# A change to a kernel

A Trainium2 kernel in raw Bass. Each change is traced through the code before it is run; then its result is given, and at the end why.

## The inputs

From the reference program:

~~~python
D_MODEL = 1024
BATCH = 1
SEQ = 128
DEPTH = 2
DEC_BATCH = 1
DEC_SEQ = 512
PAST_LEN = 128
GRID_W = 64
N_MIXERS = 2
RET_HEADS = 4
RET_DK = 256
RET_DV = 512
RET_CHUNK = 128
MLA_HEADS = 8
MLA_Q_RANK = 512
MLA_KV_RANK = 256
MLA_NOPE = 128
MLA_ROPE = 64
MLA_V = 128
ROPE_BASE = 10000.0
ATTN_BLOCK = 128
N_EXPERTS = 16
N_GROUPS = 4
EXPERTS_PER_GROUP = N_EXPERTS // N_GROUPS
TOP_K = 2
GROUP_SCORE_K = 2
EXPERT_FF = 256
EPS = 1e-6
kernel_name = "hybrid_retention_mla_moe_diffusion_step"
F32 = jnp.float32
~~~

The reference program's inputs, by name, type and shape:

~~~text
x_prompt: float32 [1, 128, 1024]
x_sample: float32 [1, 512, 1024]
state_ret_fwd: float32 [1, 1, 4, 256, 512]
state_ret_bwd: float32 [1, 1, 4, 256, 512]
cache_mla_ckv: float32 [1, 1, 128, 256]
cache_mla_kpe: float32 [1, 1, 128, 64]
c: float32 [1, 1024]
c_ctx: float32 [1024]
w_ada: float32 [2, 1024, 6144]
b_ada: float32 [2, 6144]
norm1: float32 [2, 1024]
norm2: float32 [2, 1024]
norm_final: float32 [1024]
ret_w_in: float32 [1, 1024, 8192]
ret_decay: float32 [1, 2, 4]
ret_gn: float32 [1, 2, 2048]
ret_w_out: float32 [1, 2048, 1024]
mla_w_in: float32 [1, 1024, 832]
mla_q_norm: float32 [1, 512]
mla_kv_norm: float32 [1, 256]
mla_w_uq: float32 [1, 512, 1536]
mla_w_uk: float32 [1, 256, 8, 128]
mla_w_uv: float32 [1, 256, 8, 128]
mla_w_o: float32 [1, 1024, 1024]
w_router: float32 [1024, 16]
router_bias: float32 [16]
moe_w_gate: float32 [2, 16, 1024, 256]
moe_w_up: float32 [2, 16, 1024, 256]
moe_w_down: float32 [2, 16, 256, 1024]
~~~

## The kernel

This version passes the check below. Parts that the changes do not touch are left out, as marked.

~~~python
from contextlib import ExitStack
import numpy as np
import concourse.bass as bass
from concourse import mybir
F32 = mybir.dt.float32
I32 = mybir.dt.int32
ALU = mybir.AluOpType
ACT = mybir.ActivationFunctionType
AX = mybir.AxisListType
P = 128
D = 1024
KT = D // P
TS = 512
T = 640
NT = T // P
PT = NT - 1
EPS = 1e-6
RH, DK, DV = 4, 256, 512
# ... lines 19 to 27 left out
NSS = len(STATES)
SLICES_LOOP = {4: 0, 5: 1, 6: 2, 8: 3}
SLICES_FIRST = {4: 4, 5: 5, 6: 6, 7: 7}
# ... lines 31 to 37 stand in the diff
BANK_OF = {"P1": 1, "P2": 1, "P6": 2, "P7": 2, "P5": 0, "P3": 0, "P4": 3, "PR": 3}
ADDS = {name: i + 1 for i, name in enumerate(("T1", "T2", "T3", "T4", "u2", "u3", "C22", "C21", "C12"))}
COPIES = {"p1": 1, "PR": 2, "C11": 3}
# ... lines 41 to 44 left out
GBANK = {"P1_0": 1, "P2_0": 1, "P5_0": 1, "P3_0": 1, "P1_1": 0, "P2_1": 0, "P5_1": 0, "P3_1": 0, "PR_0": 3, "PR_1": 2,
# ... lines 46 to 50 left out
T_BANK = {0: (4, 6, 0, 2, 4), 2: (0, 0, 0, 0, 0)}
# ... lines 52 to 59 left out
def gate_prod(h, name):
    return h * 32 + (17 + GPROD.index(name))
def gate_add(h, name):
    return h * 32 + (23 + GADDS.index(name))
def gate_copy(h, name):
    return h * 18 + (7 + GCOPIES.index(name))
def slices_done(h):
    return h * 4 + 4
class Count:
    def __init__(self, step=1):
        self.step, self.base, self.n = step, 0, 0
    def next(self, k=1):
# ... lines 72 to 76 left out
        self.start, self.per, self.first = self.base + self.n * self.step, per, first
# ... lines 78 to 81 left out
class Step:
    def __init__(self, reg, per, u):
# ... lines 84 to 87 left out
        self.half = reg * (per // 2) + u // 2
# ... lines 89 to 93 left out
class Chain:
    def __init__(self, eng, sem):
        self.eng, self.sem, self.c = eng, sem, Count()
    def link(self, ins):
        ins.then_inc(self.sem, 1)
        self.eng.wait_ge(self.sem, self.c.next())
def build(nc, a, out):
    ctx = ExitStack()
    with ctx:
# ... lines 103 to 105 left out
        def S(name):
            if name not in sems:
                sems[name] = ctx.enter_context(nc.semaphore(name))
            return sems[name]
        x = sb("x", [P, NT, D])
        wr = sb("wr", [P, 5 * 4096 + KT * T])
        arena = sb("arena", [P, ARENA])
        ident = sb("ident", [P, P])
        ones = sb("ones", [P, P])
        before = sb("before", [P, P])
        vraw = sb("vraw", [P, P])
        vraw2 = sb("vraw2", [20, P])
        vt1 = sb("vt1", [P, P])
        vt2 = sb("vt2", [P, 20])
        mod = sb("mod", [P, 2, 48, 2])
        mod_rows = sb("mod_rows", [96, P])
        a1 = sb("a1", [P, 2, 8, 2])
# ... lines 123 to 136 left out
        half = sb("half", [P, 1])
# ... lines 138 to 142 left out
        ss = sb("ss", [P, 8])
        rs = sb("rs", [P, 8])
# ... lines 145 to 165 left out
        PSUM = ctx.enter_context(nc.psum_tensor("banks", [P, 8, 512], F32))
        bank = [PSUM[:, i, :] for i in range(8)]
        def banks(b, n):
            return PSUM[:, b:b + n, :].rearrange("p b n -> p (b n)")
# ... lines 170 to 183 left out
        R = carve([("mask", 1024), ("qdec", 1024), ("q", 1280), ("k", 1280), ("v", 2560), ("sg", 1024),
# ... lines 185 to 226 left out
        GBUF = {"C22_0": yy[:, 2, :], "C22_1": yy[:, 3, :], "C11_0": yy[:, 0, :], "C11_1": yy[:, 1, :],
# ... lines 228 to 237 left out
        M = carve([("rows", 6144), ("rt", 1200), ("h2", 2048), ("xg", 2048), ("xgT", 2048),
# ... lines 239 to 263 left out
        A = carve([("wq", 3072), ("wk", 512), ("kT", 1536), ("qT", 1280), ("qpe", 1280), ("P", 1280), ("PT", 1280),
# ... lines 265 to 282 left out
        xn = [R["y"][:, 0:2048].rearrange("p (b d) -> p b d", b=2), A["xn"].rearrange("p (b d) -> p b d", b=2)]
        junk = {0: R["v"][:, 0:D], 1: wr[:, 12288:12288 + D], 2: A["cqT"][:, 0:D], 3: wr[:, 16896:16896 + D], 4: M["h2"][:, D:2 * D]}
# ... lines 285 to 316 left out
        def mod_rows_out(eng, l):
            eng.wait_ge(S("set_a"), 22 + l)
            eng.dma_start(mrow[l].rearrange("m c p -> (m c) p"), mod_rows[:]).then_inc(S(f"rows_out{l}"), 16)
            eng.wait_ge(S(f"rows_out{l}"), 16)
        def tile_cols(t):
            return slice(t * P, (t + 1) * P)
# ... lines 323 to 329 left out
        def overflow(eng, l):
# ... lines 331 to 334 left out
            kind = {nc.gpsimd: "pool", nc.tensor: "pe", nc.scalar: "act", nc.vector: "dve"}
            who = [v for k, v in kind.items() if k is eng][0]
            with eng.If(r > BLK):
# ... lines 338 to 355 left out
                with eng.Fori(0, NE) as e:
                    with eng.Fori(0, nb) as b:
# ... lines 358 to 378 left out
                        if who == "pe":
# ... lines 380 to 385 left out
                            for k in range(KT):
                                mm = nc.tensor.matmul(bank[2], xgT[:, 0, k, :], gu[:, k].rearrange("p g f -> p (g f)"),
                                                      start=(k == 0), stop=(k == KT - 1))
                            mm.then_inc(S(f"ov_pe{l}"), 1)
                            eng.wait_ge(S(f"ov_ev{l}"), n * 4 + 2)
                            for j in range(2):
                                mm = nc.tensor.transpose(bank[3][:, tile_cols(j)], gact[:, 0, tile_cols(j)], ident[:])
# ... lines 393 to 402 left out
                        if who == "dve":
                            eng.wait_ge(S(f"ov_pe{l}"), n * 4 + 1)
                            nc.vector.tensor_copy(xgT[:, 0].rearrange("p k n -> p (k n)"), banks(0, 2)).then_inc(S(f"ov_ev{l}"), 1)
# ... lines 406 to 420 left out
                            nc.vector.tensor_tensor(ysb[:, 0, :], banks(4, 2), gate2, ALU.mult).then_inc(S(f"ov_ev{l}"), 1)
# ... lines 422 to 426 left out
        def _(sp):
# ... lines 428 to 434 left out
            def load(s, dst, src):
                sp.dma_start(dst, src).then_inc(S(f"ring_full{s}"), 16)
            def load_chunk(l, c, s):
                load(s, ring8(s), w_ada[l][:, :, c * 512:(c + 1) * 512])
# ... lines 439 to 451 stand in the diff
                    sp.wait_ge(S("ada_done"), slices_done(h) - 1)
                    sp.wait_ge(S("st_mm"), gate_prod(h, "P6_1") - 32)
                for off in (0, RH * DK):
                    at = off + h * DK
                    dst = ring8(0)[:, :, 0:DK] if off == 0 else ring8(0)[:, :, DK:2 * DK]
                    src = w_ret[:, :, at:at + DK] if first else w_ret[:, :, bass.ds(at, DK)]
                    load(0, dst, src)
# ... lines 459 to 493 left out
            sp.dma_start(w_rt[:, 0:KT * NE].rearrange("p (k e) -> p k e", k=KT), a["w_router"].rearrange("(k p) e -> p k e", p=P)).then_inc(S("misc_in"), 16)
# ... lines 495 to 545 left out
            def x_back(l):
# ... lines 547 to 549 left out
                for t in range(NT):
                    sp.dma_start(x[:, t, :], acc[l][t * P:(t + 1) * P, :]).then_inc(S(f"x_back{t}"), 16)
# ... lines 552 to 588 left out
            x_back(1)
# ... lines 590 to 597 left out
        def _(pool):
            g = nc.gpsimd
            g.memset(ident[:], 0.0).then_inc(S("gset"), 1)
            g.memset(ones[:], 1.0).then_inc(S("gset"), 1)
            g.memset(before[:], 1.0).then_inc(S("gset"), 1)
            g.memset(half[:], -0.5).then_inc(S("gset"), 1)
            g.memset(epsc[:], EPS).then_inc(S("gset"), 1)
            pool.wait_ge(S("gset"), 5)
            g.affine_select(out=ident[:], in_=ident[:], compare_op=ALU.not_equal, fill=1.0, base=0,
# ... lines 607 to 609 left out
            for j, (st, base, cm) in enumerate(((1, 0, -1), (-1, 0, 1), (1, 1, 0), (-1, P, 0))):
# ... lines 611 to 630 left out
            pool.wait_ge(S("set_a"), 10)
            mf, mb = mask[:, 0:4, :], mask[:, 4:8, :]
            g.affine_select(out=mf, in_=mf, compare_op=ALU.is_ge, fill=0.0, base=0,
                            pattern=[[0, 4], [1, P]], channel_multiplier=-1).then_inc(S("gset"), 1)
            g.affine_select(out=mb, in_=mb, compare_op=ALU.is_ge, fill=0.0, base=0,
# ... lines 636 to 645 stand in the diff
            def head(h, per):
                def qdec_mul(u):
                    t, r = STEPS[u + 2]
                    pool.wait_ge(S("set_a"), 18)
# ... lines 650 to 657 left out
                    g.tensor_tensor(qd[:, u % 2], qT[:, :, tile_cols(t)], c.unsqueeze(1).to_broadcast([P, 2, P]),
# ... lines 659 to 661 left out
                for i in range(10):
                    pool.wait_ge(S("stats"), h * 10 + i + 1)
                    ch.link(g.tensor_tensor(rv[:, i % 2:i % 2 + 1], mv[:, i % 2, 1:2], epsc[:], ALU.add))
                    g.tensor_tensor(rv[:, i % 2:i % 2 + 1], rv[:, i % 2:i % 2 + 1], half[:], ALU.pow)\
# ... lines 666 to 672 left out
            with pool.Fori(1, RH) as h:
                ch.c.enter(h, 1, 10)
                head(h, 10)
            ch.c.leave(RH)
            def moe(l):
                n = 2 * l + 1
                rstd(n)
# ... lines 680 to 710 left out
            rstd(2)
            for t in range(NT):
# ... lines 713 to 715 left out
                ch.link(g.tensor_scalar(rv[:, 0:1], ss[:, 6:7], 1.0 / QR, EPS, ALU.mult, ALU.add))
                ch.link(g.tensor_scalar(rv[:, 1:2], ss[:, 7:8], 1.0 / KVR, EPS, ALU.mult, ALU.add))
                g.tensor_tensor(rv[:, 0:1], rv[:, 0:1], half[:], ALU.pow).then_inc(S("lat_rstd"), 1)
                g.tensor_tensor(rv[:, 1:2], rv[:, 1:2], half[:], ALU.pow).then_inc(S("lat_rstd"), 1)
            moe(1)
            rstd(4)
        @block.tensor
        def _(pe):
            mmul, tpose = nc.tensor.matmul, nc.tensor.transpose
            full = [Count(16) for _ in range(5)]
            pe.wait_ge(S("vec_in"), 112)
# ... lines 727 to 737 stand in the diff
                        k = 2 * g + i
                        mm = mmul(bank[j % 4][32 * g:32 * g + 32, :], cond[:, 2 * k:2 * k + 32], ring8(s)[:, k, :],
                                  start=(i == 0), stop=(i == 1), tile_position=(0, 32 * g))
                mm.then_inc(S("proj_done"), 1)
            def slice_of(b, q, s):
                pe.wait_ge(S(f"ring_full{s}"), full[s].next())
                for i in range(2):
                    k = 2 * q + i
                    for g in range(4):
                        mm = mmul(bank[b][32 * g:32 * g + 32, :], cond[:, 2 * k:2 * k + 32], ring2(s)[:, i, g * 512:g * 512 + 512],
                                  start=(k == 0), stop=(k == KT - 1), tile_position=(0, 32 * g))
                mm.then_inc(S("ada_done"), 1)
            def panel_T(b, panels_before):
                pe.wait_ge(S("ada_act"), panels_before * 2 + 1)
                for m in range(4):
                    mm = tpose(bank[b][:, tile_cols(m)], stage[:, tile_cols(m)], ident[:])
                mm.then_inc(S("ada_T"), 1)
            def chunk_sum(part, j):
                pre_bank_free(j)
                pe.wait_ge(S("proj_evac"), part + 1)
                for m in range(4):
                    mm = mmul(bank[j % 4][:, 2 * m:2 * m + 2], stage[:, tile_cols(m)], pick2, start=True, stop=True)
                mm.then_inc(S("proj_done"), 1)
            def norm_T(n, src, tiles=range(NT)):
                reuse = 4 if n == 0 else 1
                for t in tiles:
                    pe.wait_ge(S("used"), n * NT + t + 1)
                    if t >= reuse:
                        pe.wait_ge(S("hTa"), n * NT + t - reuse + 1)
                        pe.wait_ge(S("hTd"), n * NT + t - reuse + 1)
                    for k in range(KT):
                        mm = tpose(banks(T_BANK[n][t], 2)[:, tile_cols(k)], src[:, t % 2, tile_cols(k)], ident[:])
                    mm.then_inc(S("tr"), 1)
            def h2_T(l, t):
                n = 2 * l + 1
                pe.wait_ge(S("h2_ready"), l * NT + t + 1)
                if t:
                    pe.wait_ge(S("hTa"), n * NT + t)
                    pe.wait_ge(S("hTd"), n * NT + t)
                for k in range(KT):
                    mm = tpose(banks(0, 2)[:, tile_cols(k)], h2b[:, t % 4, tile_cols(k)], ident[:])
                mm.then_inc(S("tr"), 1)
            def router(l, t):
                n = 2 * l + 1
                pe.wait_ge(S("hTa"), n * NT + t + 1)
                pe.wait_ge(S("hTd"), n * NT + t + 1)
                if t:
                    router_sum(l, t - 1)
                elif l == 0:
                    pe.wait_ge(S("ada_act"), 10)
                for i in range(2):
                    for g in range(4):
                        k = 2 * g + i
                        mm = mmul(bank[ST_BANK[l]][32 * g:32 * g + 32, 0:P], w_rt[:, NE * k:NE * k + 32], h2T[:, t % 2, k, :],
                                  start=(i == 0), stop=(i == 1), tile_position=(0, 32 * g))
                mm.then_inc(S("router_mm"), 1)
            def router_sum(l, t):
                pe.wait_ge(S("rt_copied"), l * (NT + 1) + t + 1)
                mmul(bank[R_BANK[l]][:, t * NE:(t + 1) * NE], s_T[:, tile_cols(t)], pick16, start=True, stop=True)\
# ... lines 797 to 812 stand in the diff
                        pe.wait_ge(S("ln_done"), h * 10)
                        pe.wait_ge(S("kd_ready"), h * NSS)
                        pe.wait_ge(S("set_a"), 22)
                    elif t == 1:
# ... lines 817 to 819 left out
                    for j in range(4):
                        mm = tpose(bank[4 + t % 2][:, tile_cols(j)], yy[:, t, tile_cols(j)], ident[:])
                    mm.then_inc(S("yt_done"), 1)
                y_T(0)
                for t in range(NT):
# ... lines 825 to 830 left out
                    for hf in range(2):
                        if t:
                            pe.wait_ge(S("op_evac"), h * 10 - 10 + 2 * t + hf - 1)
                        for j in range(4):
                            mm = mmul(bank[6 + hf][:], yT[:, t % 2, j, :],
# ... lines 836 to 846 left out
            def products(h, f, slot):
                first = isinstance(h, int)
                B = w_blocks(f, slot)
                def product(name, start):
                    dst = bank[BANK_OF[name]]
                    x_, w_ = X[X_OF[name]], B[W_OF[name]]
                    for r in range(2):
                        for k in range(4):
                            lhs = w_[:, k, r, :] if f == 0 else x_[:, k, r * P:r * P + P]
                            rhs = x_[:, k, :] if f == 0 else w_[:, k, :]
                            mm = mmul(dst[:, r * 256:r * 256 + 256], lhs, rhs, start=(start and r == 0 and k == 0),
# ... lines 858 to 861 left out
                elif not first:
                    pe.wait_ge(S("st_d"), h * 32 + 4)
# ... lines 864 to 869 stand in the diff
                        for k in range(KT):
                            mm = mmul(bank[3][:, tile_cols(j)], w[:, k, tile_cols(j)], hT[:, k, TS:T], start=(k == 0), stop=(k == KT - 1))
                else:
                    for k in range(KT):
                        mm = mmul(bank[3][:], hT[:, k, TS:T], ring8(slot)[:, k, :], start=(k == 0), stop=(k == KT - 1))
# ... lines 875 to 888 left out
            def gate_product(h, name):
                W = gate_w(isinstance(h, int))
                p, tile = name.split("_")
# ... lines 892 to 894 left out
                elif name == "P1_1":
                    pe.wait_ge(S("st_d"), add_no(h, 1, "C12"))
                elif name == "PR_1":
                    pe.wait_ge(S("ring_full3"), full[3].next())
                elif p == "P2":
                    pe.wait_ge(S("st_a"), gate_copy(h, "p1_" + tile))
                elif name == "P6_0":
                    pe.wait_ge(S("st_a"), gate_copy(h, "PR_1"))
                    pe.wait_ge(S("st_d"), gate_add(h, "T2"))
                elif p == "P7":
                    pe.wait_ge(S("st_d"), gate_add(h, "u2_" + tile))
                elif name == "P6_1":
                    pe.wait_ge(S("st_d"), gate_add(h, "u3_0"))
                elif p == "P5":
                    pe.wait_ge(S("st_a"), gate_copy(h, "C11_" + tile))
                elif name == "P4_1":
                    pe.wait_ge(S("st_a"), gate_copy(h, "PR_0"))
                    pe.wait_ge(S("st_d"), gate_add(h, "T4"))
                elif p == "P3":
                    pe.wait_ge(S("st_d"), gate_add(h, "C22_" + tile))
                elif name == "P4_0":
                    pe.wait_ge(S("st_d"), gate_add(h, "C21_1"))
                dst = bank[GBANK[name]]
                if p == "PR":
                    for k in range(KT):
                        mm = mmul(dst, hT[:, k, TS:T], ring8(2 + int(tile))[:, k, :], start=(k == 0), stop=(k == KT - 1))
# ... lines 921 to 926 left out
            def head(h):
# ... lines 928 to 967 left out
                for i, (t, r) in enumerate(STEPS):
# ... lines 969 to 971 left out
                    mm = mmul(bank[5][:], attm[:, r, t, :], vv[:, t, :], start=True, stop=not latent)
                    if latent:
# ... lines 974 to 978 left out
                        for j in range(2):
                            mm = mmul(bank[5][:], qd[:, u % 2, j, :], St[:, r, j, :], start=False, stop=(j == 1))
                    mm.then_inc(S("o_done"), 1)
                    if u >= 0:
# ... lines 983 to 987 left out
                        for j in range(2):
                            mm = mmul(bank[6 + j][:], kd[:, u % 2, tile_cols(j)], vv[:, STATES[u][0], :], start=True, stop=True)
# ... lines 990 to 992 left out
                    for name in AFTER_STEP.get(i, ()):
# ... lines 994 to 1004 left out
            def rows_T(l):
                pe.wait_ge(S("modB"), l + 1)
                tpose(bank[4][0:96, 0:P], mod[:, l].rearrange("p m c -> p (m c)"), ident[:]).then_inc(S("rows_T"), 1)
# ... lines 1008 to 1015 left out
            for f in full:
                f.leave(RH)
# ... lines 1018 to 1026 stand in the diff
                if l == 0:
                    pe.wait_ge(S("op_evac"), 10 * RH)
                idle_products(IDLE_BANK[l], 8)
# ... lines 1030 to 1032 left out
                idle_products(IDLE_BANK[l], 20)
# ... lines 1034 to 1036 left out
                mmul(bank[5][:, 0:NT * NE], before[:], flat, start=True, stop=False)
                for j in range(NT - 1):
                    mmul(bank[5][:, (j + 1) * NE:NT * NE], ones[:],
                         msk[:, j:j + 1, :].to_broadcast([P, NT - 1 - j, NE]), start=False, stop=(j == NT - 2))
                mmul(bank[5][:, NT * NE:2 * NT * NE], ones[:], flat, start=True, stop=True).then_inc(S("rank_done"), 1)
                idle_products(IDLE_BANK[l], 8)
                pe.wait_ge(S("onehot"), l + 1)
                for q in range(2 * NT):
                    g = q % 4
                    mm = mmul(bank[6][32 * g:32 * g + 32, P:2 * P], sent[:, q].rearrange("p o e -> p (o e)"), onehot[:, q, :],
# ... lines 1047 to 1049 left out
                mmul(bank[6][:, 0:32], sums_T, pick32[:], start=True, stop=True).then_inc(S("ids_mm"), 1)
                def gathered_T(e):
                    pe.wait_ge(S(f"gath{e.par}"), l * 128 + e.half * 16 + 16)
                    pe.wait_ge(S("xa"), l * NE + e.n)
                    pe.wait_ge(S("xd"), l * NE + e.n)
                    for k in range(KT):
                        mm = tpose(banks(0, 2)[:, tile_cols(k)], xg[:, e.par, tile_cols(k)], ident[:])
                    mm.then_inc(S("tr_done"), 1)
                def gate_up(e):
# ... lines 1059 to 1062 left out
                    for k in range(KT):
                        mm = mmul(bank[2][:], xgT[:, e.par, k, :], expert_w(e.buf)[0][:, k].rearrange("p g f -> p (g f)"),
                                  start=(k == 0), stop=(k == KT - 1))
                    mm.then_inc(S("gu_done"), 1)
                def act_T(e):
                    pe.wait_ge(S("act"), l * NE + e.n + 1)
                    pe.wait_ge(S("actT"), l * NE + e.n)
                    for j in range(2):
                        mm = tpose(bank[3][:, tile_cols(j)], gact[:, e.par, tile_cols(j)], ident[:])
# ... lines 1072 to 1112 left out
            def lat_T(t):
# ... lines 1114 to 1127 left out
                tpose(bank[b0 + 1][:, tile_cols(2)], kp, ident[:]).then_inc(S("lat_tr"), 1)
            def latent(t):
                pe.wait_ge(S("hTa"), 2 * NT + t + 1)
                pe.wait_ge(S("hTd"), 2 * NT + t + 1)
# ... lines 1132 to 1244 left out
            def o_T(t):
# ... lines 1246 to 1248 left out
                for k in range(KT):
                    mm = tpose(banks(2, 2)[:, tile_cols(k)], o_all[:, t, tile_cols(k)], ident[:])
                mm.then_inc(S("o_tr"), 1)
            o_T(0)
            for t in range(NT):
# ... lines 1254 to 1257 left out
                for hf in range(2):
                    if t:
                        pe.wait_ge(S("mo_evac"), 2 * t + hf - 1)
                    for k in range(KT):
                        mm = mmul(bank[4 + hf][:], oTb[:, t % 2, k, :], w_o[:, k, hf * 512:hf * 512 + 512],
                                  start=(k == 0), stop=(k == KT - 1))
# ... lines 1264 to 1270 left out
        def _(act):
            A_ = nc.scalar.activation
            ch = Chain(act, S("act_step"))
            act.wait_ge(S("vec_in"), 112)
            ch.link(A_(lg[:], lg[:], ACT.Exp))
            ch.link(A_(lg[:], lg[:], ACT.Copy, scale=-1.0))
            act.wait_ge(S("gset"), 20)
            A_(cdec[:], lg[:], ACT.Exp, scale=float(P)).then_inc(S("set_a"), 1)
            for r in range(2):
                ch.link(A_(lgk[:, 4 * r:4 * r + 4], lg[:, 4 * r:4 * r + 4], ACT.Copy, scale=pf[:, r:r + 1]))
            A_(kdec[:], lgk[:], ACT.Exp).then_inc(S("set_a"), 1)
            for r in range(2):
                ch.link(A_(dist[:, r, :], dist[:, r, :], ACT.Relu))
            for c in range(8):
                A_(mask[:, c, :], dist[:, c // 4, :], ACT.Exp, scale=lg[:, c:c + 1]).then_inc(S("set_a"), 1)
            for c in range(8):
                A_(qdec[:, c, :], dist[:, 2 + c // 4, :], ACT.Exp, scale=lg[:, c:c + 1]).then_inc(S("set_a"), 1)
            act.wait_ge(S("rows_T"), 1)
            A_(cond[:, 0:16].rearrange("p (k c) -> p c k", c=2), bank[7][:, 112:128].rearrange("p (c k) -> p c k", c=2), ACT.Silu)\
                .then_inc(S("set_a"), 1)
# ... lines 1291 to 1299 stand in the diff
                else:
                    act.wait_ge(S("x_add"), 10 * RH + (n // 2 - 1) * NT + t + 1)
                if t:
                    act.wait_ge(S("sq"), n * NT + t)
                A_(junk[n], x[:, t, :], ACT.Square, accum_out=ss[:, t:t + 1]).then_inc(S("sq"), 1)
            def chunk_stage(n):
                act.wait_ge(S("proj_done"), n + 1)
                A_(stage[:], bank[n % 4], ACT.Copy).then_inc(S("proj_evac"), 1)
            def chunk_evac(c, n):
# ... lines 1309 to 1319 stand in the diff
            def panel_evac(b, l, panel, panels_before):
                act.wait_ge(S("ada_T"), panels_before + 1)
# ... lines 1322 to 1333 stand in the diff
                ins.then_inc(S("hTa"), 1)
            def h2_evac(l, t):
                act.wait_ge(S("tr"), (2 * l + 1) * NT + t + 1)
                if t >= 2:
                    act.wait_ge(S("router_mm"), l * NT + t - 1)
                A_(h2T[:, t % 2, 0:4, :].rearrange("p k n -> p (k n)"), bank[0], ACT.Copy).then_inc(S("hTa"), 1)
# ... lines 1340 to 1350 stand in the diff
                    act.wait_ge(S("op_done"), h * 10 - 10 + 2 * t - 2)
                A_(yT[:, t % 2].rearrange("p j n -> p (j n)"), bank[4 + t % 2], ACT.Copy).then_inc(S("yt_evac"), 1)
            def product_copies(h, f):
# ... lines 1354 to 1358 left out
                if f == 0:
                    dst, src = qk4[:, :, :, TS:T], bank[3].rearrange("p (c j n) -> p c j n", c=2, j=2)
                else:
                    dst, src = vv[:, PT, :], bank[3]
                A_(dst, src, ACT.Copy).then_inc(S("st_a"), 1)
                act.wait_ge(S("st_mm"), prod_no(h, f, "P2"))
                A_(result(f, 0, 0), pair(bank[BANK_OF["P2"]]), ACT.Copy).then_inc(S("st_a"), 1)
            def gate_silu(h, name):
                p, tile = name.split("_")
                if p in ("PR", "C11"):
                    src = name if p == "PR" else "P2_" + tile
                    act.wait_ge(S("st_mm"), gate_prod(h, src))
                    A_(GBUF[name], bank[GBANK[src]], ACT.Silu).then_inc(S("st_a"), 1)
# ... lines 1372 to 1374 left out
            def head(h):
                first = isinstance(h, int)
                product_copies(h, 0)
                if first:
                    act.wait_ge(S("set_a"), 10)
                    act.wait_ge(S("set_a"), 18)
# ... lines 1381 to 1409 left out
            def rows_evac(l):
# ... lines 1411 to 1413 left out
                A_(mod_rows[:], bank[4][0:96, 0:P], ACT.Copy).then_inc(S("set_a"), 1)
# ... lines 1415 to 1465 left out
            def normalise(t):
                act.wait_ge(S("rstd"), 2 * NT + t + 1)
                if t >= 2:
                    act.wait_ge(S("tr"), 2 * NT + t - 1)
                A_(xn[1][:, t % 2, :], x[:, t, :], ACT.Copy, scale=rs[:, t:t + 1]).then_inc(S("used"), 1)
# ... lines 1471 to 1475 left out
            def lat_squares(t):
# ... lines 1477 to 1481 left out
                A_(lat_junk[:, 0:512], bank[b0], ACT.Square, accum_out=ss[:, 6:7]).then_inc(S("lat_sq"), 1)
                A_(lat_junk[:, 512:768], bank[b0 + 1][:, 0:256], ACT.Square, accum_out=ss[:, 7:8]).then_inc(S("lat_sq"), 1)
# ... lines 1484 to 1507 left out
            def expo(h, t):
# ... lines 1509 to 1513 left out
                A_(pr[:, gp, 0:w], banks(2 * (t % 2), 2)[:, 0:w], ACT.Exp, bias=nmx[:, gp:gp + 1], scale=SCALE,
                   accum_out=sm_sum[:, t:t + 1]).then_inc(S("ex_done"), 1)
            def probT_evac(h, t):
# ... lines 1517 to 1521 left out
                A_(prT[:, gp].rearrange("p k n -> p (k n)")[:, 0:w], banks(4, 2)[:, 0:w], ACT.Copy).then_inc(S("pt_a"), 1)
# ... lines 1523 to 1546 left out
            for t in range(NT):
                square(3, t)
# ... lines 1549 to 1555 left out
            for t in range(NT):
                square(4, t)
        @block.vector
        def _(dve):
            v = nc.vector
# ... lines 1561 to 1566 stand in the diff
                v.scalar_tensor_tensor(out=a1[:, l], in0=mod[:, l, 8:16, :], scalar=1.0,
                                       in1=cols2(vt1[:, 96 + 8 * l:104 + 8 * l], 8), op0=ALU.add, op1=ALU.mult)\
                    .then_inc(S("modA"), 1)
            def mod_rest(l, lo):
                if lo < 48:
                    m = mod[:, l, lo:48, :]
                    ch.link(v.tensor_tensor(m, m, cols2(vt1[:, 48 * l + lo:48 * l + 48], 48 - lo), ALU.add))
# ... lines 1574 to 1593 stand in the diff
                    dve.wait_ge(S("rows_in"), 96 * l + 96)
                dve.wait_ge(S("rstd"), n * NT + t + 1)
                if t >= 4:
                    dve.wait_ge(S("tr"), n * NT + t - 3)
                    dve.wait_ge(S("h2_first"), 16 * l + 16)
                hb = h2b[:, t % 4, :]
                v.scalar_tensor_tensor(out=hb, in0=x[:, t, :], scalar=rs[:, t:t + 1], in1=rows[:, 0, c, :],
                                       op0=ALU.mult, op1=ALU.mult).then_inc(S("used"), 1)
                dve.wait_ge(S("used"), n * NT + t + 1)
                v.tensor_tensor(hb, hb, rows[:, 1, c, :], ALU.add).then_inc(S("h2_ready"), 1)
            def h2_evac(l, t):
                dve.wait_ge(S("tr"), (2 * l + 1) * NT + t + 1)
                if t >= 2:
                    dve.wait_ge(S("router_mm"), l * NT + t - 1)
                v.tensor_copy(h2T[:, t % 2, 4:8, :].rearrange("p k n -> p (k n)"), bank[1]).then_inc(S("hTd"), 1)
            dve.wait_ge(S("gset"), 20)
            v.memset(cond[:, 16:46], 0.0).then_inc(S("pick2_set"), 1)
# ... lines 1611 to 1625 stand in the diff
                    for hf in range(2):
                        n = h * 10 + (2 * t + hf - 10)
                        dve.wait_ge(S("op_done"), n + 1)
# ... lines 1629 to 1636 left out
                            h2_evac(0, t - 1)
                        h2_rows(0, t)
            def x_sums():
# ... lines 1640 to 1647 stand in the diff
                        dve.wait_ge(S("st_d"), 2)
                    v.tensor_tensor(X[name], X[p_], X[q_], op).then_inc(S("st_d"), 1)
            def product_sums(h, f, slot):
# ... lines 1651 to 1677 left out
            def head(h):
# ... lines 1679 to 1702 left out
                def weight_sum(name):
                    if name == "T1":
                        dve.wait_ge(S("st_mm"), gate_prod(h, "PR_0"))
                        ins = v.tensor_tensor(g_b11, g_b12, g_b11, ALU.subtract)
                    elif name == "T2":
                        dve.wait_ge(S("st_d"), gate_add(h, "T1"))
                        ins = v.tensor_tensor(t2, g_b22, g_b11, ALU.subtract)
                    elif name == "T3":
                        dve.wait_ge(S("st_mm"), gate_prod(h, "PR_1"))
                        ins = v.tensor_tensor(g_b12, g_b22, g_b12, ALU.subtract)
                    else:
                        dve.wait_ge(S("st_d"), gate_add(h, "T2"))
                        dve.wait_ge(S("st_mm"), gate_prod(h, "P2_1"))
                        ins = v.tensor_tensor(g_b21, t2, g_b21, ALU.subtract)
                    ins.then_inc(S("st_d"), 1)
                def gate_sum(name):
                    c, tile = name.split("_")
                    made = {"u2": "P6", "u3": "P7", "C22": "P5", "C21": "P4", "C12": "P3"}[c] + "_" + tile
                    dve.wait_ge(S("st_mm"), gate_prod(h, made))
                    src, dst = bank[GBANK[made]], GBUF[name]
                    if c in ("u2", "u3"):
                        dve.wait_ge(S("st_a"), gate_copy(h, "p1_" + tile))
                        ins = v.tensor_tensor(dst, src, GBUF["p1_" + tile], ALU.add)
                    elif c == "C22":
                        dve.wait_ge(S("st_d"), gate_add(h, "u3_" + tile))
                        ins = v.tensor_tensor(dst, src, GBUF["u3_" + tile], ALU.add)
                    elif c == "C21":
                        dve.wait_ge(S("st_d"), gate_add(h, "C22_" + tile))
                        ins = v.scalar_tensor_tensor(out=dst, in0=src, scalar=-1.0, in1=dst, op0=ALU.mult, op1=ALU.add)
                    else:
                        dve.wait_ge(S("st_d"), gate_add(h, "u2_" + tile))
                        ins = v.tensor_tensor(dst, src, dst, ALU.add)
# ... lines 1735 to 1743 left out
                for i, (t, r) in enumerate(STEPS):
# ... lines 1745 to 1748 left out
                    if i >= 2:
# ... lines 1750 to 1754 left out
                        else:
                            ins = v.scalar_tensor_tensor(out=s, in0=s, scalar=col(cdec, r), in1=banks(6, 2),
# ... lines 1757 to 1784 left out
            dve.wait_ge(S("set_a"), 2)
# ... lines 1786 to 1797 left out
            def moe(l):
# ... lines 1799 to 1888 left out
                def gate2_rows(e):
                    kind = is_prompt[:, e.n:e.n + 1] if isinstance(e.n, int) else is_prompt[:, bass.ds(e.n, 1)]
# ... lines 1891 to 1893 left out
                def y_evac(e):
                    dve.wait_ge(S("down_done"), l * NE + e.n + 1)
                    dve.wait_ge(S("gate2_set"), l * NE + e.n + 1)
                    if not (isinstance(e.n, int) and e.n < 2):
                        dve.wait_ge(S(f"y_out{e.par}"), l * (112 if e.par else 128) + e.half * 16)
                    v.tensor_tensor(ysb[:, e.par, :], banks(4 + 2 * e.par, 2), gate2, ALU.mult).then_inc(S("yd"), 1)
# ... lines 1900 to 1922 left out
                for t in range(NT):
                    dve.wait_ge(S(f"x_back{t}"), 32 + 16 * l)
                    dve.wait_ge(S("op_done"), 10 * RH + l * NT + t + 1)
                    v.tensor_tensor(x[:, t, :], x[:, t, :], banks((4, 6, 2, 4, 6)[t], 2), ALU.add).then_inc(S("x_add"), 1)
# ... lines 1927 to 1932 left out
            def final(t):
                if t == 0:
                    dve.wait_ge(S("misc_in"), 64)
                dve.wait_ge(S("rstd"), 4 * NT + t + 1)
# ... lines 1937 to 1941 left out
            def latent(t):
# ... lines 1943 to 1952 left out
                for o in range(2):
                    ins = v.tensor_tensor(m[:, :, o, :], kp[:, :, 1 - o, :], sn[:, :, o, :], ALU.mult)
# ... lines 1955 to 1957 left out
                for o in range(2):
                    ins = v.tensor_tensor(swap(kr[:, t % 2, 64:128])[:, :, 1 - o, :], swap(kro[:, 0:64])[:, :, o, :],
# ... lines 1960 to 1983 left out
            def head_evac(h):
                p = h % 2
                def rotate(dst, src, cols):
                    for j in range(2):
                        rows_of = slice(64 * j, 64 * j + 64)
                        for g in range(2):
                            ins = v.tensor_tensor(dst[64 * g:64 * g + 64, j], src[rows_of], CS[rows_of, g, cols], ALU.mult)
# ... lines 1991 to 2103 left out
~~~

## The check

Each version is built for the chip and then run in the instruction-level simulator with its race detector on. The run must end, and the outputs must be finite and agree with the reference within bounds. A version can fail by a data race, a semaphore race, a deadlock, NaN or inf, wrong values, a read of memory that it has not written, or a refusal by the build. The simulator fills memory that was never written with NaN and refuses most reads of bytes that still belong to an earlier tile.

## Change 1, to the kernel above

~~~diff
--- before.py
+++ after.py
@@ -31,7 +31,9 @@
 SLOTS_FIRST = [0, 1, 0, 1, 0, 1, 0, 1]
 SLOTS_LOOP = [1, 0, 1, 1]
 PRE_CHUNKS = 4
-PRE_ORDER = [(kind, c) for c in range(PRE_CHUNKS) for kind in ("part", "sum")]
+PRE_CHUNK_ORDER = (0, 2, 1, 3)
+PRE_ORDER = [(kind, c) for c in PRE_CHUNK_ORDER for kind in ("part", "sum")]
+FIRST_TILES = (0, 1, 4, 2, 3)
 PRE_SLOTS = (2, 3, 4, 1)
 PRE = len(PRE_ORDER)
 PROD = {name: i + 1 for i, name in enumerate(("P1", "PR", "P2", "P6", "P5", "P7", "P4", "P3"))}
@@ -439,13 +441,11 @@
             def load_slice(l, panel, k, s):
                 cols = slice(panel * 2048, panel * 2048 + 2048) if isinstance(panel, int) else bass.ds(panel * 2048, 2048)
                 load(s, ring2(s), w_ada[l][:, 2 * k:2 * k + 2, cols])
-            load_chunk(0, 0, PRE_SLOTS[0])
-            load_chunk(0, 1, PRE_SLOTS[1])
-            load_chunk(0, 2, PRE_SLOTS[2])
-            load_chunk(0, 3, PRE_SLOTS[3])
-            for t in range(NT):
+            for t in FIRST_TILES:
                 src = a["x_prompt"][0] if t == PT else a["x_sample"][0, ORDER[t] * P:(ORDER[t] + 1) * P, :]
                 sp.dma_start(x[:, t, :], src).then_inc(S(f"x_back{t}"), 16)
+            for c in PRE_CHUNK_ORDER:
+                load_chunk(0, c, PRE_SLOTS[c])
             def head_loads(h):
                 first = isinstance(h, int)
                 if not first:
@@ -636,10 +636,10 @@
                             pattern=[[0, 4], [-1, P]], channel_multiplier=1).then_inc(S("gset"), 1)
             ch = Chain(pool, S("pool_step"))
             def rstd(n):
-                for t in range(NT):
-                    pool.wait_ge(S("sq"), n * NT + t + 1)
+                for i, t in enumerate(FIRST_TILES if n == 0 else range(NT)):
+                    pool.wait_ge(S("sq"), n * NT + i + 1)
                     if n:
-                        pool.wait_ge(S("used"), n * NT - NT + t + 1)
+                        pool.wait_ge(S("used"), n * NT - NT + i + 1)
                     ch.link(g.tensor_scalar(rs[:, t:t + 1], ss[:, t:t + 1], 1.0 / D, EPS, ALU.mult, ALU.add))
                     g.tensor_tensor(rs[:, t:t + 1], rs[:, t:t + 1], half[:], ALU.pow).then_inc(S("rstd"), 1)
             rstd(0)
@@ -727,11 +727,15 @@
             pe.wait_ge(S("gset"), 20)
             tpose(bank[7][:, 0:P], vraw[:], ident[:])
             tpose(bank[7][:, P:P + 20], vraw2[:], ident[0:20, 0:20]).then_inc(S("rows_T"), 1)
+            def idle_products(b, n):
+                for _ in range(n):
+                    mmul(bank[b][:, 0:P], ident[:], ident[:], start=True, stop=True)
             def pre_bank_free(j):
                 if j >= 3:
                     pe.wait_ge(S("proj_evac"), j - 2)
             def chunk(j, s):
                 pre_bank_free(j)
+                idle_products(j % 4, 12)
                 pe.wait_ge(S(f"ring_full{s}"), full[s].next())
                 for i in range(2):
                     for g in range(4):
@@ -797,16 +801,20 @@
                     .then_inc(S("rt_sum"), 1)
             pe.wait_ge(S("set_a"), 19)
             pe.wait_ge(S("pick2_set"), 3)
+            pe.wait_ge(S("set_a"), 21)
+            norm_T(0, xn[0], (0, 1))
             for j, (kind, c) in enumerate(PRE_ORDER):
                 if kind == "part":
                     chunk(j, PRE_SLOTS[c])
                 else:
                     chunk_sum(PRE_ORDER.index(("part", c)), j)
+                if j == 5:
+                    pe.wait_ge(S("proj_evac"), 6)
+                    norm_T(0, xn[0], (2,))
             pe.wait_ge(S("proj_evac"), PRE)
-            pe.wait_ge(S("set_a"), 21)
-            norm_T(0, xn[0])
-            pe.wait_ge(S("hTa"), NT)
-            pe.wait_ge(S("hTd"), NT)
+            norm_T(0, xn[0], (3, 4))
+            idle_products(1, 12)
+            pe.wait_ge(S("hTa"), 2)
             def out_proj(h, slot):
                 def y_T(t):
                     if t == 0:
@@ -864,6 +872,9 @@
                 product("P1", True)
                 if f:
                     pe.wait_ge(S("st_d"), add_no(h, 0, "C21"))
+                if f == 0 and first:
+                    pe.wait_ge(S("hTa"), 3)
+                    pe.wait_ge(S("hTd"), 3)
                 if f == 0:
                     w = ring8(slot)
                     for j in range(4):
@@ -1018,9 +1029,6 @@
             out_proj(RH, 4)
             pe.wait_ge(S("yt_evac"), NT * RH)
             rows_T(1)
-            def idle_products(b, n):
-                for _ in range(n):
-                    mmul(bank[b][:, 0:P], ident[:], ident[:], start=True, stop=True)
             IDLE_BANK = (7, 2)
             def moe(l):
                 router(l, NT - 2)
@@ -1291,9 +1299,7 @@
             A_(vt1[:], bank[7][:, 0:P], ACT.Copy).then_inc(S("set_a"), 1)
             A_(vt2[:], bank[7][:, P:P + 20], ACT.Copy).then_inc(S("set_a"), 1)
             def square(n, t):
-                if n == 0:
-                    act.wait_ge(S(f"x_back{t}"), 16)
-                elif n == 1:
+                if n == 1:
                     act.wait_ge(S("x_add"), 10 * RH - 10 + 2 * t + 2)
                 elif n == 3:
                     act.wait_ge(S("mx_add"), 2 * t + 2)
@@ -1309,11 +1315,6 @@
                 act.wait_ge(S("proj_done"), n + 1)
                 A_(mod[:, 0, 4 * c:4 * c + 4, :], bank[n % 4][:, 0:8].rearrange("p (m c) -> p m c", c=2), ACT.Copy)\
                     .then_inc(S("proj_evac"), 1)
-            for j, (kind, c) in enumerate(PRE_ORDER):
-                if kind == "part":
-                    chunk_stage(j)
-                else:
-                    chunk_evac(c, j)
             def panel_stage(b, slices):
                 act.wait_ge(S("ada_done"), slices)
                 A_(stage[:], bank[b], ACT.Copy).then_inc(S("ada_act"), 1)
@@ -1322,12 +1323,13 @@
                 dst = mod[:, l, 16 * panel:16 * panel + 16, :] if isinstance(panel, int) else mod[:, l, bass.ds(panel * 16, 16), :]
                 src = bank[b].rearrange("p (m g r) -> p g m r", m=4, g=4)[:, :, :, 0:2]
                 A_(dst.rearrange("p (g m) c -> p g m c", g=4), src, ACT.Copy).then_inc(S("ada_act"), 1)
-            def norm_evac(n, l, t):
+            def norm_evac(n, l, i):
+                t = FIRST_TILES[i] if n == 0 else i
                 c = 1 if t == PT else 0
-                act.wait_ge(S("tr"), n * NT + t + 1)
-                if t == 0:
-                    act.wait_ge(S("modA"), l + 1)
-                src = bank[T_BANK[n][t]]
+                act.wait_ge(S("tr"), n * NT + i + 1)
+                if i == 0:
+                    act.wait_ge(S("modA"), 2 * l + 1)
+                src = bank[T_BANK[n][i]]
                 for k in range(4):
                     ins = A_(hT[:, k, tile_cols(t)], src[:, tile_cols(k)], ACT.Identity,
                              scale=a1[:, l, k, c:c + 1], bias=mod[:, l, k, c:c + 1])
@@ -1340,11 +1342,18 @@
             def router_copy(l, t):
                 act.wait_ge(S("router_mm"), l * NT + t + 1)
                 A_(s_T[:, tile_cols(t)], bank[ST_BANK[l]][:, 0:P], ACT.Copy).then_inc(S("rt_copied"), 1)
-            for i in range(NT + 2):
-                if i < NT:
-                    square(0, i)
-                if i >= 2:
-                    norm_evac(0, 0, i - 2)
+            for i, t in enumerate(FIRST_TILES):
+                act.wait_ge(S(f"x_back{t}"), 16)
+                if i:
+                    act.wait_ge(S("sq"), i)
+                A_(junk[0], x[:, t, :], ACT.Square, accum_out=ss[:, t:t + 1]).then_inc(S("sq"), 1)
+            for j, (kind, c) in enumerate(PRE_ORDER):
+                if kind == "part":
+                    chunk_stage(j)
+                else:
+                    chunk_evac(c, j)
+                for i in {3: (0, 1), 5: (2,), 7: (3, 4)}.get(j, ()):
+                    norm_evac(0, 0, i)
             def y_evac(h, t):
                 act.wait_ge(S("yt_done"), h * NT - NT + t + 1)
                 if t >= 2:
@@ -1561,6 +1570,13 @@
             ch = Chain(dve, S("dve_step"))
             def cols2(ap, n):
                 return ap.unsqueeze(2).to_broadcast([P, n, 2])
+            def mod_half(half):
+                for m0 in (0, 8):
+                    m = mod[:, 0, m0 + 4 * half:m0 + 4 * half + 4, :]
+                    ch.link(v.tensor_tensor(m, m, cols2(vt1[:, m0 + 4 * half:m0 + 4 * half + 4], 4), ALU.add))
+                v.scalar_tensor_tensor(out=a1[:, 0, 4 * half:4 * half + 4], in0=mod[:, 0, 8 + 4 * half:12 + 4 * half, :], scalar=1.0,
+                                       in1=cols2(vt1[:, 96 + 4 * half:100 + 4 * half], 4), op0=ALU.add, op1=ALU.mult)\
+                    .then_inc(S("modA"), 1)
             def mod_first(l, hi):
                 m = mod[:, l, 0:hi, :]
                 ch.link(v.tensor_tensor(m, m, cols2(vt1[:, 48 * l:48 * l + hi], hi), ALU.add))
@@ -1574,20 +1590,22 @@
                 m = mod[:, l, 32:40, :]
                 v.scalar_tensor_tensor(out=m, in0=m, scalar=1.0, in1=cols2(vt2[:, 8 * l:8 * l + 8], 8),
                                        op0=ALU.add, op1=ALU.mult).then_inc(S("modB"), 1)
-            def h_evac(n, l, t):
+            def h_evac(n, l, i):
+                t = FIRST_TILES[i] if n == 0 else i
                 c = 1 if t == PT else 0
-                dve.wait_ge(S("tr"), n * NT + t + 1)
-                dve.wait_ge(S("modA"), l + 1)
-                src = bank[T_BANK[n][t] + 1]
+                dve.wait_ge(S("tr"), n * NT + i + 1)
+                dve.wait_ge(S("modA"), l + 2)
+                src = bank[T_BANK[n][i] + 1]
                 for k in range(4):
                     ins = v.tensor_scalar(hT[:, 4 + k, tile_cols(t)], src[:, tile_cols(k)], a1[:, l, 4 + k, c:c + 1],
                                           mod[:, l, 4 + k, c:c + 1], ALU.mult, ALU.add)
                 ins.then_inc(S("hTd"), 1)
-            def normalise(t):
-                dve.wait_ge(S("rstd"), t + 1)
-                if t >= 2:
-                    dve.wait_ge(S("tr"), t - 1)
-                v.tensor_scalar(xn[0][:, t % 2, :], x[:, t, :], rs[:, t:t + 1], None, ALU.mult).then_inc(S("used"), 1)
+            def normalise(i):
+                t = FIRST_TILES[i]
+                dve.wait_ge(S("rstd"), i + 1)
+                if i >= 2:
+                    dve.wait_ge(S("tr"), i - 1)
+                v.tensor_scalar(xn[0][:, i % 2, :], x[:, t, :], rs[:, t:t + 1], None, ALU.mult).then_inc(S("used"), 1)
             def h2_rows(l, t):
                 n, c = 2 * l + 1, 1 if t == PT else 0
                 if t == 0:
@@ -1611,15 +1629,16 @@
             v.memset(w_rt[:, KT * NE:KT * NE + NE], 0.0).then_inc(S("pick2_set"), 1)
             v.tensor_reduce(pick32[:], ident[:].rearrange("p (g c) -> p c g", g=4), AX.X, ALU.add)\
                 .then_inc(S("pick2_set"), 1)
+            for i in range(4):
+                normalise(i)
             dve.wait_ge(S("set_a"), 21)
+            dve.wait_ge(S("proj_evac"), 4)
+            mod_half(0)
+            normalise(4)
             dve.wait_ge(S("proj_evac"), PRE)
-            mod_first(0, 16)
-            normalise(0)
-            normalise(1)
-            for t in range(NT):
-                h_evac(0, 0, t)
-                if t + 2 < NT:
-                    normalise(t + 2)
+            mod_half(1)
+            for i in range(NT):
+                h_evac(0, 0, i)
             def op_evac(h):
                 for t in range(NT):
                     c = 1 if t == PT else 0
@@ -1640,8 +1659,8 @@
                 for name, (p_, q_, op) in (("S1", ("A21", "A22", ALU.add)), ("S2", ("S1", "A11", ALU.subtract)),
                                            ("S3", ("A11", "A21", ALU.subtract)), ("S4", ("A12", "S2", ALU.subtract))):
                     if name == "S1":
-                        dve.wait_ge(S("hTa"), NT - 1)
-                        dve.wait_ge(S("hTd"), NT - 1)
+                        dve.wait_ge(S("hTa"), NT)
+                        dve.wait_ge(S("hTd"), NT)
                     elif name == "S2":
                         dve.wait_ge(S("st_d"), 1)
                     elif name == "S4":
~~~

### Trace

1. Hunks, in order.
- Constants: `PRE_CHUNK_ORDER = (0, 2, 1, 3)`, so PRE_ORDER is part0, sum0, part2, sum2, part1, sum1, part3, sum3. `FIRST_TILES = (0, 1, 4, 2, 3)`.
- SP: x tiles load first in FIRST_TILES order (`x_back{t}`), then the four chunks (`ring_full`).
- Pool: `rstd(n)` counts `sq`/`used` by position i and uses tile t for columns.
- PE: `idle_products` moves up, and each `chunk` runs 12 of them into bank j%4.
- PE: `norm_T` splits into (0,1), (2,) after j=5, and (3,4). Then `idle_products(1, 12)`, and the waits hTa NT and hTd NT become hTa 2.
- PE `products`: for h=0, f=0, hTa 3 and hTd 3 are waited before PR.
- ACT: squares first, then chunk evacuation interleaved with `norm_evac(0,0,i)`. modA becomes 2l+1.
- DVE: `mod_half`, `h_evac` and `normalise` by position, modA l+2, new order of calls.
- DVE `x_sums`: hTa/hTd NT-1 becomes NT.

2. Loads. PE waits `ring_full{s}` per slot, with PRE_SLOTS[c] used on both sides: c=0 slot 2, c=2 slot 4, c=1 slot 3, c=3 slot 1. ACT waits `x_back{t}` for its own t. Each tile has its own semaphore, so DMA completion order is irrelevant here.

3. Pool `rstd(0)`: at i=2 it waits sq 3. ACT's third Square is tile 4 and writes ss[:,4:5], and Pool reads ss[:,4:5]. For n=1, i equals t, as before. The indices match.

4. Do the new idle products in `chunk` overwrite anything? `pre_bank_free(j)` runs first. j=0,1,2 use banks 0,1,2, not yet used by a reader. j=3 waits proj_evac 1, bank 3 unused. j=4 (bank 0) waits 2, which covers evacuation of j=0. j=5 (bank 1) waits 3, covering j=1. j=6 (bank 2) waits 4, covering j=2. j=7 (bank 3) waits 5, covering j=3. Operands are `ident` in fp32, as already used by the transposes, with gset 20 waited. The chunk's own start=True comes later on the same engine, and matmuls complete in program order. No harm from these.

5. Early `norm_T(0, xn[0], (0, 1))`: T_BANK[0] gives banks 4,5 and 6,7. Bank 7 held the vraw transposes and was read into cond, vt1 and vt2. The printed set_a increments before `head(0)` are cdec 1, kdec 1, mask 8, qdec 8, cond 1, vt1, vt2 = 21, and `pe.wait_ge(S("set_a"), 21)` covers all three. Tile position 2 goes to banks 0,1, last used by j=4 and j=5; `pe.wait_ge(S("proj_evac"), 6)` covers both.

6. Deadlock question. DVE normalise(0), (1) need rstd 1, 2, which need only squares. PE gives tr 1, 2; normalise(2), (3) follow. ACT evacuates j=0..3 (proj_evac 4), then norm_evac(0) waits modA 1. DVE `mod_half(0)` needs proj_evac 4 and gives it. normalise(4) waits tr 3; PE reaches that after proj_evac 6, which ACT gives after norm_evac(0), (1), neither needing DVE further. ACT norm_evac(2) needs tr 3. j=6,7 give proj_evac 8, then mod_half(1) and modA 2. PE position 4 waits hTa 1 and hTd 1, and DVE h_evac(0) follows modA 2. No cycle.

7. Are the mod halves right? Chunk c writes mod 4c..4c+3. After proj_evac 4, chunks 0 and 2 are in: mod 0..3 and 8..11. mod_half(0) touches exactly those, and ACT reads a1 0..3 and mod 0..3. mod_half(1) takes 4..7 and 12..15 after PRE. For l=1, modA reaches 3 after mod_first, and both 2l+1 and l+2 are 3. Each link orders the same-engine read; DVE's a1 read waits modA 2.

8. normalise(4) writes xn slot 0 after tr 3, which covers the transposes of position 2. normalise(3) writes slot 1 after tr 2. Both are covered.

9. Now the tail on PE:
`norm_T(0, xn[0], (3, 4))`, `idle_products(1, 12)`, `pe.wait_ge(S("hTa"), 2)`.
Position 3 writes banks 2,3 after used 4. Position 4 writes banks 4,5 after used 5, hTa 1, hTd 1. Then `mmul(bank[b][:, 0:P], ident[:], ident[:], ...)` writes bank 1 columns 0..127. Who still reads bank 1? Position 2 (tile 4) was transposed into banks 0,1, and DVE's `src = bank[T_BANK[n][i] + 1]` at i=2 is bank 1; its k=0 reads columns 0..127 to make hT[:, 4, 512:640]. Is anything ordering that read before the idle products?

10. Waits held by PE at that point: proj_evac 8 (ACT's evacuations), used 5 (DVE normalise(4), issued before mod_half(1) and any h_evac), hTa 1, hTd 1. hTd 1 means only h_evac(0) is finished. h_evac(2) increments hTd to 3, and PE has not waited on 3. ACT's hTa carries no knowledge of h_evac(2). In the other direction, the DVE read waits only tr 3, met long before. So the write and the read of bank 1, all four quadrants, are unordered. DVE must run h_evac(1), four instructions, then h_evac(2), while PE has eight transposes before its idle products, so overlap is also likely in time. The Trainium skill's PSUM page says two engines on one bank and quadrant at once raise a collision and that readers mostly get wrong data.

11. The removed `pe.wait_ge(S("hTd"), NT)` formerly closed later uses too. For h=0, f=0, P1 writes bank 1 (BANK_OF) and PR writes bank 3. The printed waits before PR are hTa 3 and hTd 3, while position 3's half in bank 3 is read by h_evac(3), which gives hTd 4. That looks like a second exposure of the same type; some lines before P1 are left out, so only the idle-product case rests wholly on printed lines. P1's operands may need only tiles 0,1 and k 0..3, but X_OF is left out.

12. x_sums now waits hTa/hTd 5, correct since the last sample tile is position 4.

13. Weighing: the start-up order has no cycle, and the values would be right if the accesses were ordered. The bank 1 overwrite has no ordering on any schedule, so the race detector should report idle_products(1, 12) against h_evac(0, 0, 2). Wrong hT values for tile 4 could follow, but the race is met first. The forecast is a data race in PSUM.

Verdict before the run: it fails with a data race (chance of passing: 4 in 100).

### Result

The version failed with a data race.

~~~text
PsumBankConflict: PSUM bank conflict (core 0): PE WRITE(banks) and the earlier DVE READ(banks) both use PSUM bank 1, partitions 0-31, and nothing orders them: the earlier instruction is DVE instruction #26 and engine PE is only synchronized with DVE instructions through #18.
Prior Instruction I-6371 : DVE TensorScalarPtr out=[dt.float32@wr_set+25472:[[25600, 128], [1, 128]]] in=[dt.float32@banks_set+896:[[4096, 128], [1, 128]], dt.float32@a1_set+15:[[32, 128], [1, 1]], dt.float32@mod_set+15:[[192, 128], [1, 1]]] op0=AluOpType.mult reverse0=False op1=AluOpType.add reverse1=False apply_transpose=False is_tensor_scalar_addr=False is_scalar_tensor_tensor=False is_tensor_tensor_scan=False negate_second_output=False  update:S[hTd]++1
Current Instruction I-1623 :  PE Matmult out=[dt.float32@banks_set+512:[[4096, 128], [1, 128]]] in=[dt.float32@ident_set:[[128, 128], [1, 128]], dt.float32@ident_set:[[128, 128], [1, 128]]] start_tensor_calc=True stop_tensor_calc=True tile_size=(128, 128) tile_position=(0, 0) 
~~~

## Trying a fix

Steps 9 and 10 found this fault. The PE write at `banks_set+512` is `idle_products(1, 12)`; DVE #26, reading from +896, is the `k=3` read of `h_evac(0, 0, 2)`. PE knows DVE only through #18. Step 11's exposures at `P1` and `PR` need the same care.

~~~diff
--- before.py
+++ after.py
@@ -814,6 +814,7 @@
             pe.wait_ge(S("proj_evac"), PRE)
             norm_T(0, xn[0], (3, 4))
-            idle_products(1, 12)
             pe.wait_ge(S("hTa"), 2)
+            idle_products(6, 12)
+            pe.wait_ge(S("hTd"), 3)
             def out_proj(h, slot):
                 def y_T(t):
@@ -875,5 +876,5 @@
                 if f == 0 and first:
                     pe.wait_ge(S("hTa"), 3)
-                    pe.wait_ge(S("hTd"), 3)
+                    pe.wait_ge(S("hTd"), 4)
                 if f == 0:
                     w = ring8(slot)
~~~

Bank 6 was last read by `norm_evac(0, 0, 1)`, which `hTa` 2 closes. `hTd` 3 then frees bank 1 for `P1`, and `hTd` 4 frees bank 3 for `PR`. All transposes are issued before these waits, so no cycle arises. Later products should be covered by `x_sums` waiting for all five tiles. The main risk is a left-out wait, such as a ring reload in the old chunk order, that the first race hid. Chance of passing: 77 in 100.

The patched version passed the check.

The pass confirms the patched order in the simulator; no chip ran it. The patch cures the fault: the idle products use bank 6, which ACT has finished reading, and `P1` and `PR` wait for the DVE reads of banks 1 and 3. `P1` now stands after `h_evac(0, 0, 2)`, as their shared bank 1 requires, and so after `h_evac(0, 0, 1)`, which the vector engine issues earlier. That `P1` and `PR` would have failed alone was not tested. The fear of a left-out ring reload was a guess, and no such fault appeared.

## Why change 1 failed

The rule that decides is ownership by bank and 32-partition quadrant, stated by the message and by the Trainium skill's PSUM page: the idle write takes columns 0..127 and the reported read columns 384..511, and they still conflict. The `k=0` read of the same evacuation takes columns 0..127 as well and is just as unordered, so the idle products could also overwrite data not yet read. Before the change no idle products stood there, and waits of `hTa` and `hTd` for `NT` = 5 preceded the head products. A chip could be harmed: the page reports the collision error and wrong read data when such accesses overlap.

The trace in hindsight. Steps 9 and 10 decided it: they named the bank, the evacuation and how little of DVE's work PE had waited for. Step 9 picked the k=0 read; the message names the k=3 read of the same evacuation. The exposures of step 11, `P1` in bank 1 and `PR` in bank 3, were not run alone and partly rest on left-out lines; the patched version waits for `hTd` 3 and 4 there. Its pass, with the interleaved start-up kept, supports the absence of deadlock argued in step 6.

To carry over. When a matmul into PSUM is added or moved, filler included, or a wait before it is lowered, list every access by another engine to the same bank and quadrants, and check that a wait or a chain of waits orders the matmul against each of them, whichever columns are touched.
